# A change to a kernel

A Trainium2 kernel in Tile. Each change is traced through the code before it is run; then its result is given, and at the end why.

## The inputs

From the reference program:

~~~python
D_MODEL = 1024
BATCH = 1
SEQ = 1024
DEPTH = 1
EPS = 1e-6
CHUNK = 128
SSD_INNER = D_MODEL
SSD_HEADDIM = 64
SSD_HEADS = SSD_INNER // SSD_HEADDIM
SSD_GROUPS = 2
SSD_STATE = 128
SSD_CONV = 4
SSD_CONV_DIM = SSD_INNER + 2 * SSD_GROUPS * SSD_STATE
LRU_WIDTH = D_MODEL
LRU_BLOCKS = 4
LRU_BLOCK = LRU_WIDTH // LRU_BLOCKS
LRU_CONV = 4
LRU_C = 8.0
RET_HEADS = 4
RET_QK_DIM = D_MODEL // (2 * RET_HEADS)
RET_V_DIM = D_MODEL // RET_HEADS
RET_WIDTH = RET_HEADS * RET_V_DIM
ROPE_BASE = 10000.0
FFN_DIM = 3 * D_MODEL
FFN_CONV = 3
N_BRANCHES = 3
IN_SPLITS = (SSD_INNER, SSD_CONV_DIM, SSD_HEADS, LRU_WIDTH, LRU_WIDTH,
             RET_HEADS * RET_QK_DIM, RET_HEADS * RET_QK_DIM, RET_WIDTH, RET_WIDTH,
             N_BRANCHES * D_MODEL)
IN_PROJ_DIM = sum(IN_SPLITS)
kernel_name = 'hybrid_ssd_rglru_retention_gated_block'
~~~

The reference program's inputs, by name, type and shape:

~~~text
x: float32 [1, 1024, 1024]
norm_mix: float32 [1, 1024]
w_in: float32 [1, 1024, 10768]
ssd_conv_w: float32 [1, 4, 1536]
ssd_conv_b: float32 [1, 1536]
ssd_dt_bias: float32 [1, 16]
ssd_a_log: float32 [1, 16]
ssd_d: float32 [1, 16]
ssd_norm: float32 [1, 1024]
lru_conv_w: float32 [1, 4, 1024]
lru_conv_b: float32 [1, 1024]
lru_w_a: float32 [1, 4, 256, 256]
lru_b_a: float32 [1, 1024]
lru_w_i: float32 [1, 4, 256, 256]
lru_b_i: float32 [1, 1024]
lru_lambda: float32 [1, 1024]
w_branch: float32 [1, 3, 1024, 1024]
w_o: float32 [1, 1024, 1024]
norm_ffn: float32 [1, 1024]
ffn_w_in: float32 [1, 1024, 6144]
ffn_conv_w: float32 [1, 3, 3072]
ffn_conv_b: float32 [1, 3072]
ffn_w_out: float32 [1, 3072, 1024]
norm_final: float32 [1024]
~~~

## The kernel

This version passes the check below. Parts that the changes do not touch are left out, as marked.

~~~python
import heapq
import numpy as np
import concourse.bass as bass
import concourse.tile as tile
from concourse import mybir
F32 = mybir.dt.float32
F32R = mybir.dt.float32r
AF = mybir.ActivationFunctionType
ALU = mybir.AluOpType
PSUM = bass.MemoryType.PSUM
DRAM = bass.MemoryType.DRAM
P = 128
# ... lines 13 to 15 left out
H = 512
NF = 24
EPS = 1e-6
W = H + 4
O = 4
SLOTS = {
# ... lines 22 to 44 left out
class Plan:
# ... lines 46 to 48 left out
    def buf(self, name, tag, shape=(P, W), dt=F32):
        return Buf(name, tag, shape, dt)
    def op(self, engs, fn, r=(), w=(), prio=0.0, table=None):
        o = Op()
        o.engs, o.fn, o.prio, o.table = engs, fn, prio, table
# ... lines 54 to 83 left out
    def schedule(self, slots):
# ... lines 85 to 99 left out
        done = []
# ... lines 101 to 118 left out
        while events:
            t = heapq.heappop(events)
            while done and done[0][0] <= t:
                _, _, o = heapq.heappop(done)
# ... lines 123 to 138 left out
            for e in engines:
# ... lines 140 to 188 left out
                dur = o.engs[e]
# ... lines 190 to 203 left out
        return sorted(ops, key=lambda o: (o.start, o.idx))
def fap(ap, n):
    return ap
class K:
# ... lines 208 to 210 left out
        self.now = 0.0
        self.nconv = 0
    def act(self, out, in_, func=AF.Copy, r=(), w=(), n=H, prio=None, scale=None, bias=None):
        kw = {}
        dur = 0.093 + 0.000833 * n
        def fn(e):
            kw = {}
            if scale is not None:
                kw["scale"] = scale() if callable(scale) else scale
# ... lines 220 to 226 stand in the diff
        engs = {"DVE": d}
        if pool and not any(b.tag in PSUMS for b in list(r) + list(w)):
            engs["POOL"] = 0.15 + 0.0021 * n
        return self.pl.op(engs, fn, r, w, self.now if prio is None else prio)
    def gps(self, fn, r, w, n=H, prio=None):
        return self.pl.op({"POOL": 0.15 + 0.0021 * n}, fn, r, w, self.now if prio is None else prio)
    def pe(self, fn, dur, r, w, prio=None):
        return self.pl.op({"PE": dur}, fn, r, w, self.now if prio is None else prio)
    def dma(self, out, in_, r, w, kb=256, prio=None):
        self.pl.op({"DMA": max(0.46, kb / 360.0)}, lambda e: e.dma_start(out(), in_()), r, w,
                   self.now if prio is None else prio)
    def E(self, name, tag="E"):
        return self.pl.buf(name, tag)
    def R(self, name, tag, n=H):
        return self.pl.buf(name, tag, (P, n), F32R)
    def PS(self, name, tag="pc"):
        return self.pl.buf(name, tag, (P, H))
    def dram(self, name):
        b = self.pl.buf(name, None)
        b.t = self.dpool.tile([P, H], F32, name=name)
        return b
    def store(self, d, src, prio=None):
        self.dma(lambda: d.t, lambda: src.t[:, O:], [src], [d], prio=prio)
    def load(self, name, tag, d, prio=None):
        b = self.E(name, tag)
        self.dma(lambda: b.t[:, O:], lambda: d.t, [d], [b], prio=prio)
        return b
    def load_in(self, name, tag, ap, prio=None):
        b = self.E(name, tag)
        n = 1
        for s in ap.shape[1:]:
            n *= s
# ... lines 259 to 265 stand in the diff
        lead, step = self.SETS[name][1:3]
        def get(p, half, t, pr, again=False):
            key = p + 4 * half, t
            if not callable(raws):
                return raws[key[0]][t]
            if again or key not in raw:
                raw[key] = raws(*key, pr)
            return raw[key]
        def split(key, p, b, pr):
# ... lines 275 to 277 left out
            self.act(lambda: h.t, ap, r=[b], w=[h], prio=pr)
            self.vec(lambda e: e.tensor_tensor(l.t, ap(), h.t.bitcast(F32), ALU.subtract),
                     [b, h], [l], pool=True, prio=pr)
# ... lines 281 to 286 left out
        for m, key in enumerate(self.OPS):
            for n, p in enumerate(order):
                pr = t - lead + step * m + 0.6 * n
                x = lambda half, tok, again=False: get(p, half, tok, pr - self.RAW, again)
                if key == "T1":
                    t1 = sub(key, p, x(0, 1), x(0, 0), pr)
                    a, b = x(0, 0), x(1, 1)
                    self.vec(lambda e, a=a, b=b, t1=t1: e.tensor_tensor(
                        a.t[:, O:], b.t[:, O:], t1.t, ALU.subtract), [b, t1], [a], prio=pr)
                elif key == "T2":
                    split(key, p, x(0, 0), pr)
                elif key == "T3":
                    sub(key, p, x(1, 1), x(0, 1), pr)
                elif key == "T4":
                    sub(key, p, x(1, 0, True), x(0, 0), pr)
# ... lines 302 to 311 stand in the diff
            q.raw, q.sums, q.A, q.ps, q.e, q.done = {}, {}, {}, {}, {}, set()
        def load(q, t, strips):
            for s in strips:
                b = q.k.pl.buf(f"wr{s}_{q.name}{len(q.done)}", "WR", (P, KT * P))
                q.k.dma(lambda b=b: b.t, lambda s=s: q.src[:, s * KT * P : (s + 1) * KT * P], [], [b], kb=512,
                        prio=t - q.k.STRIP + 0.1 * s)
                q.raw[s] = b
            q.sums, q.A = {}, {}
        def block(q, key):
            b, h = q.raw[int(key[1]) - 1], int(key[2]) - 1
            return b, (lambda: b.t[:, h * H : (h + 1) * H])
        SUMS = {"S1": ("A21", "A22", ALU.add), "S2": ("S1", "A11", ALU.subtract),
                "S3": ("A11", "A21", ALU.subtract), "S4": ("A12", "S2", ALU.subtract)}
        def operand(q, key, t):
            if key[0] == "A":
                return q.block(key)
            if key not in q.sums:
# ... lines 329 to 332 left out
                elif key == "S1":
                    s = q.k.PS(f"{q.name}{key}_{len(q.done)}", "ch")
                else:
                    s = a if key == "S2" else b
                q.k.vec(lambda e: e.tensor_tensor(s.t, aap(), bap(), op), [a, b], [s], prio=t - 1.0)
                q.sums[key] = (s, lambda: s.t)
            return q.sums[key]
        def prep(q, prods, t, step):
            for n, j in enumerate(prods):
                key = q.k.PROD[j][0]
                pr = t + n * step - q.k.PREP
                b, ap = q.operand(key, pr)
                h = q.k.R(f"{q.name}{key}h", "AH")
                l = q.k.R(f"{q.name}{key}l", "AL")
                q.k.act(lambda h=h: h.t, ap, r=[b], w=[h], prio=pr)
# ... lines 348 to 361 stand in the diff
                ps = q.ps[bank]
                ah, al = q.A[j]
                for m, p in enumerate(q.order):
                    bh, bl = q.bset[bop, p]
                    def fn(e, m=m, p=p, bh=bh, bl=bl, ah=ah, al=al, ps=ps, start=start):
                        c = slice(p * P, (p + 1) * P)
                        kw = dict(skip_group_check=True)
# ... lines 369 to 396 stand in the diff
        mid = [j for j in self.ALL if j not in first and j not in late]
        prog = [(q, first, (0,)) for q in qs[:early]]
        prog += [(q, mid, (0, 1)) for q in qs[:early]]
        prog += [(q, [j for j in self.ALL if j not in late], (0, 1)) for q in qs[early:]]
        prog += [(q, late, (0, 1)) for q in qs if late]
        t = self.now
        for q, prods, strips in prog:
            step = paces[qs.index(q)] / 7
            q.load(t, strips)
            q.prep(prods, t, step)
            q.run(prods, t, step)
            t += step * len(prods)
        self.now = t
    def out_buf(self, name, buf, ap, ps, func=AF.Copy, tag="E"):
        o = self.E(f"o_{name}", tag) if ps else buf
        if ps or func != AF.Copy:
            self.act(lambda: o.t[:, O:], ap, func, r=[buf], w=[o])
        return o
    def use_func(self, dst, func=AF.Copy):
        def use(s, half, buf, ap, ps):
            d = dst(s, half)
            self.store(d, self.out_buf(d.name, buf, ap, ps, func))
        return use
    def conv(self, raw, halo, w, b, taps, name):
        cv = self.E(f"cv_{name}")
        if halo is None:
            self.vec(lambda e: e.memset(raw.t[:, O - 3 : O], 0.0), [], [raw], n=3, pool=True)
        else:
            self.vec(lambda e: e.tensor_copy(raw.t[:, O - 3 : O], halo()), [self.halo], [raw], n=3)
        self.act(lambda: cv.t[:, O:], lambda: raw.t[:, O:], AF.Identity, r=[raw], w=[cv],
                 scale=lambda: w(taps - 1), bias=b)
# ... lines 428 to 434 stand in the diff
        def use(s, half, buf, ap, ps):
            ch = chan(s)
            d = dst(s, half)
            raw = self.out_buf(d.name, buf, ap, ps)
            h0 = nq % 4 * 8 + s * 4
            hs = slice(h0, h0 + 3)
            cv = self.conv(raw, (lambda: self.halo.t[:, hs]) if half else None,
                           lambda k: w(ch, k), lambda: b(ch), taps, d.name)
            if not half:
                self.vec(lambda e: e.tensor_copy(self.halo.t[:, hs], raw.t[:, W - 3 :]), [raw], [self.halo], n=3)
            if func is not None:
                self.act(lambda: cv.t[:, O:], lambda: cv.t[:, O:], func, r=[cv], w=[cv])
            self.store(d, cv)
        return use
    def rstd(self, acc, n, name):
        ps = self.PS(f"ss_{name}")
        self.pe(lambda e: e.matmul(ps.t, self.c["ones"], acc.t[:, O:], start=True, stop=True), 0.86,
                [acc], [ps])
        self.act(lambda: acc.t[:, O:], lambda: ps.t, AF.Ln, r=[ps], w=[acc], scale=1.0 / n,
                 bias=lambda: self.c["eps"])
        self.act(lambda: acc.t[:, O:], lambda: acc.t[:, O:], AF.Exp, r=[acc], w=[acc], scale=-0.5)
    def sum_sq(self, ps, sqs, first, last):
        def fn(e):
# ... lines 458 to 462 left out
    def rstd_ps(self, ps, n, tmp):
        r = lambda: tmp.t[:, O : O + 4]
        self.act(r, lambda: ps.t[:, :4], AF.Sqrt, r=[ps], w=[tmp], n=4, scale=1.0 / n,
                 bias=lambda: self.c["eps"])
        self.vec(lambda e: e.reciprocal(r(), r()), [tmp], [tmp], dur=0.1)
# ... lines 468 to 470 left out
    def add_sq(self, acc, b, name, tag="L", tmp=None, pool=True):
        if acc.writer is None:
            self.act(lambda: acc.t[:, O:], lambda: b.t[:, O:], AF.Square, r=[b], w=[acc])
        else:
            sq = tmp or self.E(f"sq_{name}", tag)
            self.act(lambda: sq.t[:, O:], lambda: b.t[:, O:], AF.Square, r=[b], w=[sq])
            self.vec(lambda e: e.tensor_tensor(acc.t[:, O:], acc.t[:, O:], sq.t[:, O:], ALU.add),
                     [acc, sq], [acc], pool=pool)
# ... lines 479 to 485 stand in the diff
        op = 0.07 + 0.00105 * n
        def absx(e_):
            e, s, s2 = tmp()
            v.scalar_tensor_tensor(e, x(), -1.0, x(), ALU.mult, ALU.max)
        def head(e_):
            e, s, s2 = tmp()
            v.tensor_scalar(s, e, 2.0, None, ALU.add)
            v.reciprocal(s, s)
            v.tensor_tensor(s, s, e, ALU.mult)
            v.tensor_tensor(s2, s, s, ALU.mult)
            v.tensor_scalar(e, s2, 1.0 / 19, None, ALU.mult)
        def steps(ds):
            def fn(e_):
# ... lines 499 to 502 left out
        def tail(e_):
# ... lines 504 to 517 left out
    def load_consts(self):
# ... lines 519 to 541 left out
        self.Bdt = self.fixed("dt_", None)
        self.Bcc = self.fixed("cc_", None)
        self.Bcar = self.fixed("car_", None)
    def fixed(self, name, t):
        b = self.pl.buf(name, None)
# ... lines 547 to 549 left out
    def start(self):
        pl, c = self.pl, self.c
        x = [[None, None] for _ in range(KT)]
        acc = [self.E(f"acc_mix{t}", "K") for t in range(2)]
        self.now = -100.0
        wdt = pl.buf("wdt", "L", (P, KT * 16))
        self.dma(lambda: wdt.t, lambda: self.i["w_dt"], [], [wdt], kb=64)
# ... lines 557 to 562 stand in the diff
            for k in range(KT):
                self.now = self.START[0] + self.START[1] * t + 0.7 * k
                x[k][t] = self.load_in(f"x{k}_{t}", "C" if k % 4 < 3 else "E",
                                       self.i["xT"][k][:, t * H : (t + 1) * H])
                self.add_sq(acc[t], x[k][t], f"x{k}_{t}")
# ... lines 568 to 570 left out
            ps = self.PS(f"ss_mix{t}")
            self.now = -100.0 + self.START[2] * t
            self.sum_sq(ps, [acc[t]], True, True)
            self.rstd_ps(ps, D, acc[t])
            for k in range(KT):
                self.now = self.START[3] + self.START[4] * t + 0.7 * k
# ... lines 577 to 583 left out
        self.now = self.TDT
# ... lines 585 to 622 left out
        pr = self.PS("ps_acs")
        self.pe(lambda e: [e.transpose(pr.t[:, s * P : (s + 1) * P], tm.t[:, s * P : (s + 1) * P].bitcast(F32),
                                       c["ident"]) for s in range(4)], 0.4, [tm], [pr])
        self.Brow = self.R("acs_row", "HL")
        self.act(lambda: self.Brow.t, lambda: pr.t, r=[pr], w=[self.Brow])
        tmp2 = self.E("sp_tmp2", "L")
        g2 = lambda j: tmp2.t[:, O + j * 8 : O + j * 8 + 8]
# ... lines 630 to 634 left out
    def ssd(self, pd, zd, yd, p0, unit):
# ... lines 636 to 639 left out
        for g in range(2):
            car = self.E(f"car{g}", "C")
# ... lines 642 to 666 left out
    def ssd_pair(self, j, t, g, cm, btm, cbt, car, pd, zd, yd, acc, now):
# ... lines 668 to 671 left out
        self.now = now
# ... lines 673 to 676 left out
        xs = self.load(f"xs{nm}", "L", pd["xs", j, t])
# ... lines 678 to 680 left out
        xdt, xds = self.E(f"xdt{nm}", "C"), self.E(f"xds{nm}", "C")
# ... lines 682 to 687 left out
        pss = self.PS(f"ps_st{nm}")
        self.pe(lambda e: [e.matmul(pss.t[:, s * P : (s + 1) * P], at(btm, s), at(xds, s), start=True, stop=True)
                           for s in range(ns)], 0.22 * ns, [btm, xds], [pss])
        sv = self.E(f"sv{nm}", "C")
        carap = lambda: car.t[:, O + co : O + co + P]
        if t == 0:
            self.vec(lambda e: e.tensor_copy(at(sv, 1), pss.t[:, :P]), [pss], [sv], n=P)
        else:
            self.act(lambda: at(sv, 0), carap, r=[car], w=[sv], n=P)
        for s in range(1 if t == 0 else 0, ns):
            for hh in range(2):
                q = slice(hh * 64, hh * 64 + 64)
                last = t == 0 and s == 3
# ... lines 701 to 714 stand in the diff
            for s in range(4):
                self.act(lambda mt=mt, s=s: at(mt, s), lambda pa=pa, s=s: pa.t[:, s * P : (s + 1) * P], AF.Relu,
                         r=[pa, self.Bdt], w=[mt], n=P, scale=-1.0,
                         bias=lambda hh=hh, s=s: self.acs[:, 4 * t + s, h0 + hh, None])
            self.act(lambda mt=mt: mt.t[:, O:], lambda mt=mt: mt.t[:, O:], AF.Exp, r=[mt], w=[mt], scale=-1.0)
            self.vec(lambda e, mt=mt: e.tensor_tensor(mt.t[:, O:], mt.t[:, O:], cbt.t[:, O:], ALU.mult),
                     [mt, cbt], [mt], pool=True)
            m.append(mt)
        pso = self.PS(f"ps_of{nm}")
        s0 = 1 if t == 0 else 0
        self.pe(lambda e: [e.matmul(pso.t[:, s * P : (s + 1) * P], at(sv, s), at(cm, s), start=True, stop=True)
                           for s in range(s0, 4)], 0.22 * (4 - s0), [sv, cm], [pso])
        lo = s0 * P
        self.vec(lambda e: e.tensor_tensor(e_.t[:, O + lo :], pso.t[:, lo:], e_.t[:, O + lo :], ALU.mult),
                 [pso, e_], [e_])
        psy = self.PS(f"ps_y{nm}")
        def diag(e):
            for s in range(4):
                for hh in range(2):
# ... lines 734 to 740 stand in the diff
                 [xs, e_], [xs], pool=True)
        sz = self.load(f"sz{nm}", "L", zd[j, t])
        self.vec(lambda e: e.tensor_tensor(xs.t[:, O:], xs.t[:, O:], sz.t[:, O:], ALU.mult), [xs, sz], [xs],
                 pool=True)
        self.store(yd[j][t], xs)
        if j == 0:
            self.act(lambda: acc[t].t[:, O:], lambda: xs.t[:, O:], AF.Square, r=[xs], w=[acc[t]])
        else:
            self.act(lambda: sz.t[:, O:], lambda: xs.t[:, O:], AF.Square, r=[xs], w=[sz])
            self.vec(lambda e: e.tensor_tensor(acc[t].t[:, O:], acc[t].t[:, O:], sz.t[:, O:], ALU.add),
                     [acc[t], sz], [acc[t]], pool=True)
    def lru(self, xd, gd, yd, p0, unit):
        c = self.c
        n = 0
        for b in range(4):
            wts = []
            self.now = p0 + n * unit
            for e_ in range(2):
                j = 2 * b + e_
                raw = self.load_in(f"lw{j}", "L", self.i["w_lru"][j])
                wh, wl = self.R(f"lwh{j}", "C"), self.R(f"lwl{j}", "C")
# ... lines 762 to 765 left out
            for t in range(2):
                self.now = p0 + n * unit
                n += 1
                xb, xr = [], []
                for e_ in range(2):
# ... lines 771 to 776 left out
                    xr.append((h, l))
                for e_ in range(2):
                    self.lru_tile(2 * b + e_, t, wts[e_], xb[e_], xr, gd, yd)
    def lru_tile(self, j, t, wt, x, xr, gd, yd):
        c = self.c
        nm = f"{j}_{t}"
        wh, wl = wt
        ps = []
        for g in range(2):
            p_ = self.PS(f"ps_l{nm}{g}")
            def fn(e, g=g, p_=p_):
                for k in range(2):
                    s = slice((2 * g + k) * P, (2 * g + k + 1) * P)
                    h, l = xr[k]
# ... lines 791 to 797 stand in the diff
        self.act(lambda: tt.t[:, o], lambda: ps[0].t, AF.Sigmoid, r=[ps[0]], w=[tt],
                 bias=lambda: c["lru_b_a"][:, j : j + 1])
        self.act(lambda: ig.t[:, o], lambda: ps[1].t, AF.Sigmoid, r=[ps[1]], w=[ig],
                 bias=lambda: c["lru_b_i"][:, j : j + 1])
        self.act(lambda: q.t[:, o], lambda: tt.t[:, o], AF.Exp, r=[tt, self.Bcc], w=[q],
                 scale=lambda: self.cc[:, j : j + 1])
        self.act(lambda: tt.t[:, o], lambda: tt.t[:, o], AF.Tanh, r=[tt, self.Bcc], w=[tt],
                 scale=lambda: self.cc[:, j : j + 1])
        self.act(lambda: sq.t[:, o], lambda: q.t[:, o], AF.Square, r=[q], w=[sq])
        self.vec(lambda e: e.scalar_tensor_tensor(tt.t[:, o], sq.t[:, o], 1.0, tt.t[:, o], ALU.add, ALU.mult),
                 [sq, tt], [tt])
        self.act(lambda: tt.t[:, o], lambda: tt.t[:, o], AF.Sqrt, r=[tt], w=[tt], scale=-1.0)
        mul = lambda a, b_: self.vec(lambda e: e.tensor_tensor(a.t[:, o], a.t[:, o], b_.t[:, o], ALU.mult),
                                     [a, b_], [a], pool=True)
        mul(ig, x)
# ... lines 813 to 823 stand in the diff
    def ret(self, qd, kd, vd, sgd, yd, gl, p0, unit):
        n = 0
        for h in range(4):
            tbl = self.load_in(f"tbl{h}", "C", self.i["ret_tbl"][h])
            car = self.E(f"rcar{h}", "C")
            for t in range(2):
                self.now = p0 + n * unit
                n += 1
                self.ret_half(h, t, tbl, car, qd, kd, vd, sgd, yd, gl[h])
    def ret_half(self, h, t, tbl, car, qd, kd, vd, sgd, yd, gamma):
# ... lines 834 to 845 left out
        self.act(lambda ktm=ktm: ktm.t[:, o], lambda pt=pt: pt.t, r=[pt], w=[ktm],
                 scale=lambda h=h: c["k_dec"][:, h : h + 1])
# ... lines 848 to 852 left out
        self.vec(lambda e, sc=sc, psc=psc, tbl=tbl: e.tensor_tensor(
            c3(sc.t[:, o]), c3(psc.t), at(tbl, 0)[:, None, :].to_broadcast([P, 4, P]), ALU.mult),
            [psc, tbl], [sc])
        qx = self.E(f"qx{nm}", "C")
        self.vec(lambda e, qx=qx, q=q, tbl=tbl: e.tensor_tensor(
            c3(qx.t[:, o]), c3(q.t[:, o]), at(tbl, 1)[:, None, :].to_broadcast([P, 4, P]), ALU.mult),
            [q, tbl], [qx], pool=True)
# ... lines 860 to 868 left out
        for e_ in range(2):
# ... lines 870 to 879 left out
            for s in range(1 if t == 0 else 0, ns):
                last = t == 0 and s == 3
# ... lines 882 to 886 left out
        for e_ in range(2):
            py = self.PS(f"ps_ry{nm}{e_}")
            def fn(e, py=py, x=vt[e_], s_=st[e_], sc=sc, qx=qx, t=t):
# ... lines 890 to 900 left out
        for e_ in range(2):
            self.add_sq(acc, ys[e_], f"r{nm}", tag="L")
        self.rstd(acc, 256, f"ret{nm}")
        for e_ in range(2):
            sg = self.load(f"sg{nm}{e_}", "L", sgd[2 * h + e_, t])
            for a in (acc, sg):
                self.vec(lambda e, y=ys[e_], a=a: e.tensor_tensor(
                    y.t[:, o], y.t[:, o], a.t[:, o], ALU.mult), [ys[e_], a], [ys[e_]], pool=True)
            self.store(yd[2 * h + e_][t], ys[e_])
    def record(self, gl):
        i, c = self.i, self.c
        o = slice(O, W)
        dr = self.dram
        R4 = range(4)
# ... lines 915 to 923 stand in the diff
                return pd.setdefault((kind, base + s, half), self.dram(f"{kind}{base + s}_{half}"))
            return dst
        cw = lambda ch, k: c["ssd_conv_w"][:, ch * 4 + k : ch * 4 + k + 1]
# ... lines 927 to 960 stand in the diff
        yd = [[[dr(f"yd{b}_{k}_{t}") for t in range(2)] for k in range(KT)] for b in range(3)]
        rs = self.ssd(pd, sub("z"), yd[0], tssd + self.CORE[0], self.UNIT[0])
        self.ret(sub("q"), sub("k"), sub("v"), sub("g"), yd[2], gl, tret + self.CORE[1], self.UNIT[1])
        self.lru(sub("lx"), sub("ly"), yd[1], tlru + self.CORE[2], self.UNIT[2])
        self.now = tend
        md = None
        for nb, b in enumerate((0, 2, 1)):
            self.now = now = self.now + self.SETS[f"y{b}"][0]
            def raws(k, t, pr, b=b):
                x = self.load(f"yl{b}_{k}{t}", "C", yd[b][k][t], prio=pr)
                if b == 0:
                    self.act(lambda: x.t[:, o], lambda: x.t[:, o], r=[x], w=[x], prio=pr + 3.0,
                             scale=lambda: c["ssd_norm"][:, k : k + 1])
# ... lines 974 to 977 left out
            specs = []
            res = [[None, None] for _ in range(KT)]
            for j in R4:
                def use(s, half, buf, ap, ps, j=j, nb=nb, b=b, md=md, nd=nd, res=res):
                    k = j + 4 * s
                    g = self.load(f"gl{b}_{k}{half}", "L" if nb < 2 or j < 2 else "L", pd["gt", b, k, half],
                                  prio=self.now - self.XL)
                    if b == 0:
                        self.vec(lambda e: e.tensor_tensor(g.t[:, o], g.t[:, o], rs[half].t[:, o], ALU.mult),
                                 [g, rs[half]], [g], pool=True)
                    if ps:
                        out = self.E(f"m{b}_{k}{half}", self.rtag(j, 0) if nb == 2 else "E")
                    else:
                        out = buf
                    self.vec(lambda e: e.tensor_tensor(out.t[:, o], ap(), g.t[:, o], ALU.mult),
                             [buf, g], [out], pool=not ps)
                    if nb:
                        m = self.load(f"ml{b}_{k}{half}", "L", md[k, half], prio=self.now - self.XL)
                        self.vec(lambda e: e.tensor_tensor(out.t[:, o], out.t[:, o], m.t[:, o], ALU.add),
                                 [out, m], [out], pool=True)
                    if nb < 2:
                        nd[k, half] = dr(f"md{nb}_{k}{half}")
                        self.store(nd[k, half], out)
                    else:
                        res[k][half] = out
# ... lines 1003 to 1005 left out
        now = self.now + self.SETS["mg"][0]
        bset = self.build_set(res, R4, "mg", now)
        self.now = now
        acc = [self.E(f"acc_ffn{t}", "K") for t in range(2)]
        x2 = [[None, None] for _ in range(KT)]
        xd = {}
        specs = []
        for j in R4:
            def use(s, half, buf, ap, ps, j=j):
                k = j + 4 * s
                x = self.load_in(f"xx{k}{half}", "L", i["xT"][k][:, half * H : (half + 1) * H], prio=self.now - self.XL)
                out = self.E(f"x2_{k}{half}", self.rtag(j, 1)) if ps else buf
                self.vec(lambda e: e.tensor_tensor(out.t[:, o], ap(), x.t[:, o], ALU.add), [buf, x], [out],
                         pool=not ps)
                xd[k, half] = dr(f"xd{k}{half}")
                self.store(xd[k, half], out)
                self.add_sq(acc[half], out, f"f{k}{half}", tmp=x)
# ... lines 1023 to 1029 stand in the diff
            for k in range(KT):
                self.scale_by(x2[k][t], lambda k=k: c["norm_ffn"][:, k : k + 1], ps)
        now = self.now + self.SETS["h2"][0]
        bset = self.build_set(x2, R4, "h2", now)
        self.now = now
# ... lines 1035 to 1037 left out
        specs = []
        for f in range(NF):
            cvs = {}
            def use(s, half, buf, ap, ps, f=f, cvs=cvs):
                if s == 0:
                    raw = self.out_buf(f"fa{f}{half}", buf, ap, ps)
                    hs = slice(f % 4 * 8, f % 4 * 8 + 3)
                    cv = self.conv(raw, (lambda: self.halo.t[:, hs]) if half else None,
                                   lambda k: fw(f, k), lambda: fb(f), 3, f"fa{f}{half}")
                    if not half:
                        self.vec(lambda e: e.tensor_copy(self.halo.t[:, hs], raw.t[:, W - 3 :]), [raw],
                                 [self.halo], n=3)
# ... lines 1050 to 1056 stand in the diff
                             pool=True)
                    gd[f, half] = dr(f"g{f}{half}")
                    self.store(gd[f, half], a)
            specs.append((i["ffn_in"][f], f"ff{f}", use, "E"))
        self.quads(specs, bset, R4, [self.QT] * NF, self.SETS["h2"][3])
        acc = [self.E(f"acc_fin{t}", "K") for t in range(2)]
        x3 = [[None, None] for _ in range(KT)]
        for ch in range(3):
            now = self.now + self.SETS[f"g{ch}"][0]
            def raws(k, t, pr, ch=ch):
                return self.load(f"gl{ch}_{k}{t}", "C", gd[8 * ch + k, t], prio=pr)
# ... lines 1068 to 1070 left out
            specs = []
            for j in R4:
                def use(s, half, buf, ap, ps, j=j, ch=ch, xd=xd, nd=nd):
                    k = j + 4 * s
                    x = self.load(f"xl{ch}_{k}{half}", "L", xd[k, half], prio=self.now - self.XL)
                    out = self.E(f"x3_{ch}{k}{half}", self.rtag(j, 2) if ch == 2 else "E") if ps else buf
                    self.vec(lambda e: e.tensor_tensor(out.t[:, o], ap(), x.t[:, o], ALU.add), [buf, x], [out],
                             pool=not ps)
                    if ch < 2:
                        nd[k, half] = dr(f"xe{ch}{k}{half}")
                        self.store(nd[k, half], out)
                    else:
                        self.add_sq(acc[half], out, f"e{k}{half}", tmp=x, pool=j < 2)
                        x3[k][half] = out
# ... lines 1085 to 1091 stand in the diff
            gn = lambda k: c["norm_final"][:, k : k + 1]
            shared = self.SHARED[t]
            self.now += self.FINW
            for k in shared:
                b = x3[k][t]
                self.act(lambda b=b: b.t[:, o], lambda b=b: b.t[:, o], r=[b], w=[b], scale=lambda k=k: gn(k))
# ... lines 1098 to 1100 left out
            for k in shared + [k for k in range(KT) if k not in shared]:
                b = x3[k][t]
                if k in shared:
                    self.gps(lambda e, b=b, rsb=rsb: e.tensor_tensor(b.t[:, o], b.t[:, o], rsb.t[:, o], ALU.mult),
# ... lines 1105 to 1107 left out
                d = self.pl.buf(f"out{k}{t}", None)
                d.t = self.out[k][:, t * H : (t + 1) * H]
                self.store(d, b)
            self.now -= self.FINW
    RT = (2, 3, 2)
    SHARED, FINW = ([], [0, 1]), 20.0
    def rtag(self, j, n):
        return "C" if j < self.RT[n] else "E"
    PREP, RAW, STRIP = 14.0, 3.0, 9.0
    SETS = {
        "h": (24.0, 2.5, 8.0, 4),
        "y0": (42.0, 0.0, 2.5, 5),
        "y2": (-9.0, -5.0, 9.0, 6),
        "y1": (-6.0, -10.0, 5.0, 3),
        "mg": (15.0, 12.5, 8.5, 9),
        "h2": (19.0, 10.0, 5.5, 2),
        "g0": (51.0, 10.0, 7.0, 3),
        "g1": (67.0, 10.0, 12.0, 7),
        "g2": (-8.0, 15.0, 4.5, 20),
# ... lines 1127 to 1135 stand in the diff
        o = slice(O, W)
        def use(s, half, buf, ap, ps):
            if half not in tabs:
                hc = slice(half * H, (half + 1) * H)
                tabs[half] = [self.load_in(f"{n}{h}{half}", "E", self.i[n][:, hc], prio=self.now - 10)
                              for n in ("cos", "sin")]
            cos, sin = tabs[half]
            b = self.out_buf(f"rot{h}{s}{half}", buf, ap, ps)
            t = self.E(f"rt{h}{s}{half}")
            for a, z in ((0, 64), (64, 0)):
                self.vec(lambda e, a=a, z=z: e.tensor_tensor(
                    t.t[a : a + 64, o], b.t[z : z + 64, o], sin.t[z : z + 64, o], ALU.mult), [b, sin], [t])
            self.vec(lambda e: e.tensor_tensor(b.t[:, o], b.t[:, o], cos.t[:, o], ALU.mult), [b, cos], [b],
                     pool=True)
            self.vec(lambda e: e.tensor_tensor(b.t[:, o], b.t[:, o], t.t[:, o], ALU.add), [b, t], [b], pool=True)
            d = pd["qk"[s], h, half] = self.dram(f"rot{'qk'[s]}{h}{half}")
            self.store(d, b)
        return use
# ... lines 1154 to 1158 left out
                tc.tile_pool(name="dram", bufs=1, space=DRAM) as dpool:
# ... lines 1160 to 1175 left out
def pairs():
    z0, xbc, dt, ly, lx, q, k, vv, rg, gt = np.cumsum([0, 1024, 1536, 16, 1024, 1024, 512, 512, 1024, 1024])
# ... lines 1178 to 1197 left out
    o["w_quads"] = strips(w, cols)
# ... lines 1199 to 1260 left out
~~~

## The check

Each version is built for the chip and then run in the instruction-level simulator with its race detector on. The run must end, and the outputs must be finite and agree with the reference within bounds. A version can fail by a data race, a semaphore race, a deadlock, NaN or inf, wrong values, a read of memory that it has not written, or a refusal by the build. The simulator fills memory that was never written with NaN and refuses most reads of bytes that still belong to an earlier tile. Tile gives a tile its slot at its first write; tiles of one tag take their slots in the order in which the code first writes them, while other ready work may be reordered; a deadlock over slots is found when the kernel is built. The race detector takes semaphore waits and drains, with what follows from them, as order. Queue order serves between TensorE's matmuls and transposes, except in the row-tile case below; on another engine it does not order a compute instruction's write after an earlier compute instruction's read, whatever the distance. It also counts as data races, when nothing orders them, two engines on one PSUM bank and 32-partition quadrant, reads included; two matmuls from different row tiles of one tiling mode into one bank and quadrant; and two Pool instructions in which different Q7 cores both read or both write the same 16 partitions, the cores being counted from each operand's start partition. A wait on an engine's compute instruction covers its earlier compute instructions. Most reads of SBUF or PSUM bytes last written under another tensor's name are refused, padding included.

## Change 1, to the kernel above

~~~diff
--- before.py
+++ after.py
@@ -220,7 +220,7 @@
             if bias is not None:
                 kw["bias"] = bias() if callable(bias) else bias
             e.activation(out(), in_(), func, **kw)
-        dur += 0.093 * ((scale is not None and callable(scale)) + (bias is not None))
+        dur += (0.093 if n > P else 0.025) * ((scale is not None and callable(scale)) + (bias is not None))
         return self.pl.op({"ACT": dur}, fn, r, w, self.now if prio is None else prio, TABLES.get(func))
     def vec(self, fn, r, w, n=H, prio=None, pool=False, fast=False, dur=None):
         d = dur if dur else 0.07 + (0.00055 if fast else 0.00105) * n
@@ -259,7 +259,7 @@
         assert n <= H
         self.dma(lambda: b.t[:, O : O + n], lambda: ap, [], [b], kb=n / 2, prio=prio)
         return b
-    OPS = ("B11", "B21", "T1", "T2", "T3", "T4", "B22")
+    OPS = ("B11", "B21", "T1", "T2", "T3", "B22", "T4")
     def build_set(self, raws, order, name, t):
         res = {}
         raw = {}
@@ -302,10 +302,10 @@
                 else:
                     split(key, p, x(int(key[1]) - 1, int(key[2]) - 1), pr)
         return res
-    QT = 84 * 0.2135
+    QT = 84 * 0.2322
     PROD = {1: ("A11", "B11", "x"), 6: ("S2", "T2", "y"), 2: ("A12", "B21", "x"), 7: ("S3", "T3", "y"),
             5: ("S1", "T1", "z"), 4: ("A22", "T4", "y"), 3: ("S4", "B22", "z")}
-    ALL = (1, 5, 6, 2, 7, 4, 3)
+    ALL = (1, 5, 6, 2, 7, 3, 4)
     class Quad:
         def __init__(q, k, src, bset, order, name, use, tag="E"):
             q.k, q.src, q.bset, q.order, q.name, q.use, q.tag = k, src, bset, order, name, use, tag
@@ -348,14 +348,18 @@
                 q.k.vec(lambda e, l=l, ap=ap, h=h: e.tensor_tensor(l.t, ap(), h.t.bitcast(F32), ALU.subtract),
                         [b, h], [l], pool=True, prio=pr)
                 q.A[j] = (h, l)
-        def comb(q, out, a, bank, pr):
-            ps = q.ps[bank]
-            q.k.vec(lambda e: e.tensor_tensor(out.t[:, O:], a.t[:, O:], ps.t, ALU.add), [a, ps], [out], prio=pr)
+        def copy(q, out, oap, a, aap, pr):
+            q.k.act(oap, aap, r=[a], w=[out], prio=pr)
         def run(q, prods, t, step):
             k = q.k
+            sb = lambda b: (lambda: b.t[:, O:])
+            pp = lambda b: (lambda: b.t)
             for n, j in enumerate(prods):
                 _, bop, bank = k.PROD[j]
                 pr, end = t + n * step, t + (n + 1) * step
+                if j == 6 and "y" not in q.ps:
+                    y = q.ps["y"] = k.PS(f"y_{q.name}", "pd")
+                    q.copy(y, pp(y), q.e[1], sb(q.e[1]), pr - 1.5)
                 start = bank not in q.ps
                 if start:
                     q.ps[bank] = k.PS(f"{bank}_{q.name}", "pd")
@@ -369,28 +373,36 @@
                         e.matmul(ps.t, ah.t[:, c], bh.t, start=(start and m == 0), stop=False, **kw)
                         e.matmul(ps.t, ah.t[:, c], bl.t, start=False, stop=False, **kw)
                         e.matmul(ps.t, al.t[:, c], bh.t, start=False, stop=(m == 3), **kw)
-                    k.pe(fn, 3 * 0.2145, [ah, al, bh, bl], [ps], prio=pr + 0.01 * m)
+                    k.pe(fn, 3 * 0.2322, [ah, al, bh, bl], [ps], prio=pr + 0.01 * m)
                 q.done.add(j)
                 k.now = end
-                sb = lambda j: (lambda b=q.e[j]: b.t[:, O:])
-                if j in (1, 6, 7):
-                    o = q.e[{1: 1, 6: 2, 7: 3}[j]] = k.E(f"e{j}_{q.name}", q.tag)
                 if j == 1:
-                    k.act(lambda o=o: o.t[:, O:], lambda ps=ps: ps.t, r=[ps], w=[o], prio=end)
+                    if 6 in prods:
+                        y = q.ps["y"] = k.PS(f"y_{q.name}", "pd")
+                        q.copy(y, pp(y), ps, pp(ps), end)
+                    else:
+                        e1 = q.e[1] = k.E(f"e1_{q.name}")
+                        q.copy(e1, sb(e1), ps, pp(ps), end)
                 elif j == 2:
-                    q.use(0, 0, ps, lambda ps=ps: ps.t, True)
-                elif j in (6, 7):
-                    q.comb(o, q.e[1], "y", end)
+                    q.use(0, 0, ps, pp(ps), True)
+                elif j == 6:
+                    e2 = q.e[2] = k.E(f"e6_{q.name}", q.tag)
+                    q.copy(e2, sb(e2), ps, pp(ps), end)
+                elif j in (5, 7) and not {5, 7} <= q.done:
+                    e3 = q.e[3] = k.E(f"e{j}_{q.name}", q.tag)
+                    q.copy(e3, sb(e3), ps, pp(ps), end)
                 elif j == 4:
-                    q.comb(q.e[1], q.e[1], "y", end)
-                    q.use(1, 0, q.e[1], sb(1), False)
+                    q.use(1, 0, ps, pp(ps), True)
                 elif j == 3:
-                    q.comb(q.e[2], q.e[2], "z", end)
-                    q.use(0, 1, q.e[2], sb(2), False)
+                    e2 = q.e[2]
+                    k.vec(lambda e, e2=e2, ps=ps: e.tensor_tensor(e2.t[:, O:], e2.t[:, O:], ps.t, ALU.add),
+                          [e2, ps], [e2], prio=end)
+                    q.use(0, 1, e2, sb(e2), False)
                 if j in (5, 7) and {5, 7} <= q.done:
-                    q.comb(q.e[3], q.e[3], "z", end)
-                if j in (4, 5, 7) and {4, 5, 7} <= q.done:
-                    q.use(1, 1, q.e[3], sb(3), False)
+                    e3 = q.e[3]
+                    k.vec(lambda e, e3=e3, ps=ps: e.tensor_tensor(e3.t[:, O:], e3.t[:, O:], ps.t, ALU.add),
+                          [e3, ps], [e3], prio=end)
+                    q.use(1, 1, e3, sb(e3), False)
     def quads(self, specs, bset, order, paces, early, defer=False):
         qs = [self.Quad(self, w, bset, order, name, use, tag) for w, name, use, tag in specs]
         first, late = (1, 2), (5, 3) if defer else ()
@@ -428,7 +440,7 @@
         for s in range(1, taps):
             self.vec(lambda e, s=s: e.scalar_tensor_tensor(
                 cv.t[:, O:], raw.t[:, O - s : W - s], w(taps - 1 - s), cv.t[:, O:], ALU.mult, ALU.add),
-                [raw, cv], [cv])
+                [raw, cv], [cv], dur=0.66)
         return cv
     def use_conv(self, dst, chan, w, b, taps, func, after=None):
         nq = self.nconv = self.nconv + 1
@@ -479,7 +491,7 @@
     def scale_by(self, b, g, r):
         rap = lambda: r.t if r.tag == "pc" else r.t[:, O:]
         self.vec(lambda e: e.scalar_tensor_tensor(b.t[:, O:], b.t[:, O:], g(), rap(), ALU.mult, ALU.mult),
-                 [b, r], [b])
+                 [b, r], [b], dur=0.66)
     def softplus(self, out, w, x, tmp, n):
         v = self.nc.vector
         bufs = [b for b in w]
@@ -557,6 +569,12 @@
         self.vec(lambda e: e.tensor_tensor(
             wdt.t.rearrange("p (k h) -> p k h", h=16), wdt.t.rearrange("p (k h) -> p k h", h=16),
             c["norm_mix"][:, :, None].to_broadcast([P, KT, 16]), ALU.mult), [wdt], [wdt], n=128)
+        zero = self.E("zero", "L")
+        self.vec(lambda e: e.memset(zero.t[:, :H], 0.0), [], [zero])
+        half16 = lambda n: zero.t[:, : H // 2].bitcast(mybir.dt.bfloat16)[:, :n]
+        for n in range(SLOTS["pd"]):
+            b = self.PS(f"prime{n}", "pd")
+            self.pe(lambda e, b=b: e.matmul(b.t, half16(P), half16(H), start=True, stop=True), 0.43, [zero], [b])
         dtc = []
         for t in range(2):
             pdt = self.PS(f"ps_dt{t}", "pd")
@@ -701,14 +719,14 @@
                 self.vec(lambda e, s=s, hh=hh, q=q, last=last: e.scalar_tensor_tensor(
                     (carap() if last else at(sv, s + 1))[:, q], at(sv, s)[:, q],
                     self.dec[:, 4 * t + s, h0 + hh, None], pss.t[:, s * P : (s + 1) * P][:, q],
-                    ALU.mult, ALU.add), [sv, pss, self.Bdt], [car] if last else [sv], n=64)
+                    ALU.mult, ALU.add), [sv, pss, self.Bdt], [car] if last else [sv], dur=0.19)
         e_ = self.E(f"e{nm}", "C")
         m = []
         for hh in range(2):
             pa = self.PS(f"ps_a{nm}{hh}")
             self.pe(lambda e, pa=pa, hh=hh: e.matmul(
                 pa.t, self.sel[:, 16 * t + h0 + hh, None].to_broadcast([P, P]), self.Brow.t,
-                start=True, stop=True), 0.2135, [self.Brow], [pa])
+                start=True, stop=True), 0.2322, [self.Brow], [pa])
             q = slice(hh * 64, hh * 64 + 64)
             self.act(lambda q=q, pa=pa: e_.t[q, O:], lambda q=q, pa=pa: pa.t[q, :], AF.Exp, r=[pa], w=[e_])
             mt = self.E(f"mt{nm}{hh}", "C")
@@ -734,7 +752,7 @@
                     q = O + s * P + hh * 64
                     e.matmul(psy.t[hh * 64 : hh * 64 + 64, s * P : (s + 1) * P], xdt.t[:, q : q + 64],
                              at(m[hh], s), start=True, stop=True)
-        self.pe(diag, 1.2, [xdt] + m, [psy])
+        self.pe(diag, 1.1, [xdt] + m, [psy])
         self.vec(lambda e: e.scalar_tensor_tensor(xs.t[:, O:], xs.t[:, O:], c["ssd_d"][:, j : j + 1], psy.t,
                                                   ALU.mult, ALU.add), [xs, psy], [xs])
         self.vec(lambda e: e.tensor_tensor(xs.t[:, O + lo :], xs.t[:, O + lo :], e_.t[:, O + lo :], ALU.add),
@@ -791,7 +809,7 @@
                     e.matmul(p_.t, wh.t[:, s], h.t, start=(k == 0), stop=False)
                     e.matmul(p_.t, wh.t[:, s], l.t, start=False, stop=False)
                     e.matmul(p_.t, wl.t[:, s], h.t, start=False, stop=(k == 1))
-            self.pe(fn, 6 * 0.2135, [wh, wl] + [a for b in xr for a in b], [p_])
+            self.pe(fn, 6 * 0.2322, [wh, wl] + [a for b in xr for a in b], [p_])
             ps.append(p_)
         tt, q, sq, ig = (self.E(f"{n}{nm}", g) for n, g in (("lt", "C"), ("lq", "C"), ("ls", "C"), ("li", "L")))
         o = slice(O, W)
@@ -813,11 +831,11 @@
         mul(ig, tt)
         if t == 0:
             self.vec(lambda e: e.tensor_tensor_scan(tt.t[:, o], q.t[:, o], ig.t[:, o], 0.0, ALU.mult, ALU.add),
-                     [q, ig], [tt])
+                     [q, ig], [tt], dur=1.15)
             self.vec(lambda e: e.tensor_copy(self.lcar[:, j : j + 1], tt.t[:, W - 1 :]), [tt], [self.Bcar], n=1)
         else:
             self.vec(lambda e: e.tensor_tensor_scan(tt.t[:, o], q.t[:, o], ig.t[:, o], self.lcar[:, j : j + 1],
-                                                    ALU.mult, ALU.add), [q, ig, self.Bcar], [tt])
+                                                    ALU.mult, ALU.add), [q, ig, self.Bcar], [tt], dur=1.15)
         gl = self.load(f"lg{nm}", "L", gd[j, t])
         mul(tt, gl)
         self.store(yd[j][t], tt)
@@ -915,9 +933,6 @@
         bset = self.start()
         pd = {}
         self.now = 0.0
-        wq = iter(range(100))
-        src = lambda: i["w_quads"][next(wq)]
-        F1, F2 = self.PACE
         order1 = range(4)
         def named(kind, base):
             def dst(s, half):
@@ -927,34 +942,40 @@
         cb = lambda ch: c["ssd_conv_b"][:, ch : ch + 1]
         lw = lambda ch, k: c["lru_conv_w"][:, ch * 4 + k : ch * 4 + k + 1]
         lb = lambda ch: c["lru_conv_b"][:, ch : ch + 1]
-        specs, paces, tnow = [], [], [0.0]
-        def q(name, use, pace):
-            specs.append((src(), name, use, "E"))
-            paces.append(pace)
-            tnow[0] += pace
+        uses = {}
         for j in R4:
-            q(f"z{j}", self.use_func(named("z", 2 * j), AF.Silu), F1)
-        q("B", self.use_conv(named("B", 0), lambda s: 8 + s, cw, cb, 4, AF.Silu), F1)
-        q("C", self.use_conv(named("C", 0), lambda s: 10 + s, cw, cb, 4, AF.Silu), F1)
+            uses["z", j] = self.use_func(named("z", 2 * j), AF.Silu)
+        uses["B", 0] = self.use_conv(named("B", 0), lambda s: 8 + s, cw, cb, 4, AF.Silu)
+        uses["C", 0] = self.use_conv(named("C", 0), lambda s: 10 + s, cw, cb, 4, AF.Silu)
         for j in R4:
-            q(f"xs{j}", self.use_conv(named("xs", 2 * j), lambda s, j=j: 2 * j + s, cw, cb, 4, AF.Silu), F1)
-        tssd = tnow[0]
+            uses["xs", j] = self.use_conv(named("xs", 2 * j), lambda s, j=j: 2 * j + s, cw, cb, 4, AF.Silu)
         for j in R4:
-            q(f"lx{j}", self.use_conv(named("lx", 2 * j), lambda s, j=j: 2 * j + s, lw, lb, 4, None), F2)
+            uses["lx", j] = self.use_conv(named("lx", 2 * j), lambda s, j=j: 2 * j + s, lw, lb, 4, None)
         for h in R4:
-            q(f"qk{h}", self.use_rot(pd, h), F2)
+            uses["qk", h] = self.use_rot(pd, h)
         for j in R4:
-            q(f"v{j}", self.use_func(named("v", 2 * j)), F2)
-        tret = tnow[0]
+            uses["v", j] = self.use_func(named("v", 2 * j))
         for j in R4:
-            q(f"g{j}", self.use_func(named("g", 2 * j), AF.Silu), F2)
+            uses["g", j] = self.use_func(named("g", 2 * j), AF.Silu)
         for j in R4:
-            q(f"ly{j}", self.use_func(named("ly", 2 * j), AF.Gelu_apprx_tanh), F2)
-        tlru = tnow[0]
+            uses["ly", j] = self.use_func(named("ly", 2 * j), AF.Gelu_apprx_tanh)
         for b in range(3):
             for j in R4:
-                q(f"gt{b}{j}", self.use_func(lambda s, half, b=b, j=j: pd.setdefault(
-                    ("gt", b, j + 4 * s, half), self.dram(f"gt{b}_{j + 4 * s}_{half}")), AF.Sigmoid), F2)
+                uses[f"gt{b}", j] = self.use_func(lambda s, half, b=b, j=j: pd.setdefault(
+                    ("gt", b, j + 4 * s, half), self.dram(f"gt{b}_{j + 4 * s}_{half}")), AF.Sigmoid)
+        index = {key: n for n, key in enumerate(uses)}
+        order = [(kind, j) for kind, js in self.ORDER for j in js]
+        assert sorted(order) == sorted(uses)
+        specs, paces, tend_of = [], [], {}
+        tnow = 0.0
+        for kind, j in order:
+            specs.append((i["w_quads"][index[kind, j]], f"{kind}{j}", uses[kind, j], "E"))
+            paces.append(self.PACES.get(kind, self.PACE))
+            tnow += paces[-1]
+            tend_of[kind] = tnow
+        tssd = max(tend_of[x] for x in ("z", "B", "C", "xs"))
+        tret = max(tend_of[x] for x in ("qk", "v", "g"))
+        tlru = max(tend_of[x] for x in ("lx", "ly"))
         self.quads(specs, bset, order1, paces, self.SETS["h"][3])
         tend = self.now
         sub = lambda kind: {(j, t): pd[kind, j, t] for kk, j, t in [k for k in pd if k[0] == kind]}
@@ -1023,7 +1044,9 @@
                 x2[k][half] = out
             specs.append((i["w_o"][j], f"wo{j}", use, self.rtag(j, 1)))
         self.quads(specs, bset, R4, [self.QT] * 4, self.SETS["mg"][3], defer=True)
+        tail = self.now
         for t in range(2):
+            self.now = tail - (self.LATE[0] if t == 0 else 0.0)
             ps = self.PS(f"ss_ffn{t}")
             self.sum_sq(ps, [acc[t]], True, True)
             self.rstd_ps(ps, D, acc[t])
@@ -1050,7 +1073,7 @@
                     self.act(lambda: cv.t[:, o], lambda: cv.t[:, o], AF.Gelu_apprx_tanh, r=[cv], w=[cv])
                     cvs[half] = (cv, cv)
                 else:
-                    cvs[half, 1] = buf
+                    cvs[half, 1] = self.out_buf(f"fu{f}{half}", buf, ap, ps)
                 if half in cvs and (half, 1) in cvs:
                     a, u = cvs[half][0], cvs[half, 1]
                     self.vec(lambda e: e.tensor_tensor(a.t[:, o], a.t[:, o], u.t[:, o], ALU.mult), [a, u], [a],
@@ -1085,7 +1108,9 @@
                 specs.append((i["ffn_out"][ch, j], f"fo{ch}{j}", use, self.rtag(j, 2) if ch == 2 else "E"))
             self.quads(specs, bset, R4, [self.QT] * 4, self.SETS[f"g{ch}"][3], defer=ch == 2)
             xd = nd
+        tail = self.now
         for t in range(2):
+            self.now = tail - (self.LATE[1] if t == 0 else 0.0)
             ps = self.PS(f"ss_fin{t}")
             self.sum_sq(ps, [acc[t]], True, True)
             self.rstd_ps(ps, D, acc[t])
@@ -1127,9 +1152,13 @@
     }
     START = (-93.0, 43.0, 49.0, 9.0, -13.0)
     XL = 9.0
+    LATE = (0.0, 0.0)
     CORE = (20.0, -65.0, 20.0)
     TDT = 66.0
-    PACE = (22.5, 25.0)
+    PACE, PACES = 25.0, dict(z=22.5, B=22.5, C=22.5, xs=22.5)
+    A4 = (0, 1, 2, 3)
+    ORDER = (("z", A4), ("B", (0,)), ("C", (0,)), ("xs", A4), ("lx", A4), ("qk", A4), ("v", A4), ("g", A4),
+             ("ly", A4), ("gt0", A4), ("gt1", A4), ("gt2", A4))
     UNIT = (18.0, 22.0, 25.0)
     def use_rot(self, pd, h):
         tabs = {}
~~~

### Trace

1. Hunks, in order.
   - `act` durations, `QT`, the other `dur=` values and 0.2322: estimates for the plan.
   - `OPS`: `B22` moves ahead of `T4`. `ALL`: becomes `(1, 5, 6, 2, 7, 3, 4)`.
   - `run`: `comb` is dropped. Bank y is seeded by an ACT copy of product 1, and products 6, 7 and 4 accumulate on it. e1, e2 and e3 are rearranged, and so are the calls of `q.use`.
   - `start`: a `zero` tile of tag L, and `SLOTS["pd"]` priming matmuls of tag pd.
   - `record`: quads are named in `uses` and ordered by `ORDER`/`PACES`.
   - `LATE`: tail priorities, both 0.0.
   - FFN: the second operand passes through `out_buf`.

2. `OPS`. T1 writes `a = x(0,0)` as B22 − T1, T2 splits that buffer, T3 subtracts x(0,1) from x(1,1), and T4 uses B21 (reloaded where `raws` is callable) and x(0,0). B22 splits x(1,1), which the printed T4 line does not name, so `B22` before `T4` reads the same data. The body of `sub` is left out. The new product order 1, 5, 6, 2, 7, 3, 4 uses B11, T1, T2, B21, T3, B22, T4, which agrees with T4 coming last.

3. The A operands. S1 sits in a `ch` bank, S2 overwrites S1, and S4 overwrites S2. With 3 before 4, S4 is formed from A12 and S2, and A22 is then read from its raw strip, which none of the sums writes. Values are kept.

4. The algebra in `run`. y holds M1, then M1+M6 after 6, M1+M6+M7 after 7, and that plus M4 after 4. z holds M5, then M5+M3. e2 copies M1+M6 and later adds M5+M3. e3 copies M5 at j=5 and adds y at j=7. In the deferred case, 7 copies y to e3 and 5 adds z to it. Each block's sum matches the old one.

5. Does a matmul with `start=False` add to the ACT-written seed? The Trainium skill's PSUM page says ScalarE writes leave the written bits alone, and that a matmul without the first flag adds only where the bit is set. A prime matmul writes 128 partitions × 512 columns, so it sets every bit of its bank. The x and z groups start with a full-bank write, which clears and sets all 512 columns. `ps_dt0` and `ps_dt1` also use pd after the priming; their output shape is left out, so whether they clear columns is open. The first four quads run products (1, 2) before any y, so four full-bank x groups follow as well. `SLOTS` is left out too. This stays a possible risk and no more.

6. The priming operands. `zero.t[:, :256]` as bf16 is 512 elements, from which 128 and 512 are taken. The memset covers columns 0 to 511 in fp32, so the bytes are written under that name. bf16 matmuls into an fp32 bank of 512 columns are legal. This closes.

7. `ORDER`. `uses` is filled z, B, C, xs, lx, qk, v, g, ly, gt0, gt1, gt2, the order in which `next(wq)` was called, so `index` gives the same weights. `ORDER` names the same 48 keys, so the assert holds. `nconv` counts in the same order: B 1, C 2, xs 3 to 6, lx 7 to 10.

8. The order of the `q.use` calls, which also decides who writes the halo. Old code with (…, 7, 4, 3): `use(1, 0)` came at j=4, and `use(1, 1)` only under `{4, 5, 7} <= q.done`, so after it. New code: at j=7, with 5 already done, `if j in (5, 7) and {5, 7} <= q.done:` calls `q.use(1, 1, e3, ...)`. `q.use(1, 0, ps, ...)` comes at j=4, the last product. Does a use depend on half 0 preceding half 1?

9. For `use_func`, no: each (s, half) goes to its own DRAM tile. For `use_rot`, `tabs` fills on whichever half comes first. In the FFN, conv runs only for s=0: (0,0) at j=2, (0,1) at j=3, in order. The FFN product for s=1 waits on `half in cvs and (half, 1) in cvs`. It is tested only in the s=1 branch or after it by the printed line; half 1 at j=7 finds no `cvs[1]`, and j=3 completes it, since the `if` follows both branches.

10. For `use_conv`, yes. With half=1, `conv` emits `e.tensor_copy(raw.t[:, O - 3 : O], halo())` reading `self.halo.t[:, hs]`. The columns are written only by half 0: `e.tensor_copy(self.halo.t[:, hs], raw.t[:, W - 3 :])`. Both go through the plan in recording order, so its dependences follow the call order and the later write cannot feed the earlier read.

11. First trip by hand: quad B, nq=1, s=1: h0 = 1 % 4 · 8 + 4 = 12, hs = 12:15. It is the fifth quad, and early is 4, so its products are 1, 5, 6, 2, 7, 3, 4. j=2 writes columns 8:11 (s=0). j=7 reads columns 12:15. j=4 writes them. No earlier conv has nq % 4 = 1, so on the printed lines nobody has written 12:15 at that read. C reads 20:23, xs0 28:31, xs1 4:7 in the same way. xs2, nq=5, reads B's leftovers, so later quads would take another channel's tail.

12. Is 12:15 initialised elsewhere? The halo's creation is among lines left out. The printed uses never needed a memset before, as each half 0 came first. With a memset, the result would be finite and wrong; without one, the bytes are unwritten and carry the NaN fill into `raw`, the convolution and B's output.

13. Weighing. The s=1 halo inversion holds on every schedule, while the written-bit doubt of step 5 is only possible. Forecast: the check fails when the first s=1 half-1 convolution reads halo columns that nobody has written. A NaN report, or finite wrong values should the halo be cleared in the lines left out, are the alternatives.

Verdict before the run: it reads memory that it has not written, or goes out of bounds (chance of passing: 4 in 100).

### Result

The version read memory that it had not written, or went out of bounds.

~~~text
RuntimeError: Attempt to read data for sbuf tensor halo_82 (id: 17) accessed memory that's uninitialized
~~~

## Trying a fix

Steps 8, 10 and 11 found this: the uninitialised tensor `halo_82` is `self.halo`, read by `use(1, 1)` at j=7 before `use(1, 0)` at j=4 writes it. A repair must delay `use(1, 1)` until 4, 5 and 7 are done, keeping the new `ALL` and accumulation.

~~~diff
--- before.py
+++ after.py
@@ -403,5 +403,6 @@
                     k.vec(lambda e, e3=e3, ps=ps: e.tensor_tensor(e3.t[:, O:], e3.t[:, O:], ps.t, ALU.add),
                           [e3, ps], [e3], prio=end)
-                    q.use(1, 1, e3, sb(e3), False)
+                if j in (4, 5, 7) and {4, 5, 7} <= q.done:
+                    q.use(1, 1, q.e[3], sb(q.e[3]), False)
     def quads(self, specs, bset, order, paces, early, defer=False):
         qs = [self.Quad(self, w, bset, order, name, use, tag) for w, name, use, tag in specs]
~~~

At j=4 the half-0 use is recorded first, then the half-1 use, so the halo columns are written before they are read. In deferred quads j=5 comes after 4 and 7 and triggers the call. The sum in `e3` is formed as before, but `e3` holds its slot longer, which may strain tag E in the plan. The larger remaining doubt is whether every seeded y bank has its written bits set, including after the left-out dt matmuls. Chance of passing: 73 in 100.

The patched version passed the check.

The run confirms that delaying `use(1, 1)` closes the unwritten read; the patched version was not run on a chip. The patch cures the fault. It gives up the start of the (1, 1) work at j=7 in non-deferred quads, even for `use_func`, which carries no halo; holding back only the half-1 call inside `use_conv` would be another place, so the delay of every `use(1, 1)` was one repair and not, as the try says, one that a repair must make. The strain feared on tag E did not stop the check.

## Why change 1 failed

The rule comes from the code's call order: a half-1 call of `use_conv` needs the tail that the half-0 call of the same s has saved. Before the change, `if j in (4, 5, 7) and {4, 5, 7} <= q.done` protected the pair, since it stood after the branch that calls (1, 0).

By the code a chip would also go wrong (not run): in their s=1, half-1 calls the first four convolution quads (B, C, xs0 and xs1) would convolve leftover bytes, and xs2 would read the columns B left.

The trace in hindsight. The forecast was right. Steps 8, 10 and 11 decided it. Step 7 is false in "`ORDER` names the same 48 keys": ten for z, B, C and xs, twenty for lx, qk, v, g and ly, and twelve for the gates make 42; its assert still holds. Step 12's open doubt over a memset is settled: the message shows the bytes read were unwritten. Its other branch, that the NaN fill would be carried into `raw`, the convolution and B's output, did not happen: the run stopped at the read itself. Step 5's written-bit doubt rested on left-out `SLOTS` and `ps_dt` lines. The patched version leaves the ACT copy that seeds y untouched and passes in the simulator, which does not settle the matter for the chip. Step 10 rested partly on left-out `Plan` lines.

To carry over. When a change reorders products or loosens the condition on a callback, check every callback that carries state between calls, here the half-0 `halo` write before the half-1 read, in the new call order.
